# A change to a kernel

A Trainium2 kernel in raw Bass for eight cores. Each change is traced through the code before it is run; then its result is given, and at the end why.

## The inputs

From the reference program:

~~~python
D_MODEL = 1024
BATCH = 8
SEQ = 8192
DEPTH = 1
N_META = 16
BLOCK = 128
PAD = BLOCK - N_META
HG_HEADS = 4
HG_K = 128
HG_V = 128
HG_KW = HG_HEADS * HG_K
HG_VW = HG_HEADS * HG_V
SUB = 16
ATT_HEADS = 8
ATT_KV_HEADS = 2
HEAD_DIM = 64
ATT_QW = ATT_HEADS * HEAD_DIM
ATT_KVW = ATT_KV_HEADS * HEAD_DIM
WINDOW = 128
ROPE_THETA = 10000.0
N_BRANCH = 2
D_FF = ((-(-8 * D_MODEL // 3) + 255) // 256) * 256
EPS = 1e-5
ALPHA = (2.0 * DEPTH) ** 0.25
BETA = (8.0 * DEPTH) ** -0.25
SPLIT_SIZES = (HG_KW, HG_KW, HG_VW, HG_VW, ATT_QW, ATT_KVW, ATT_KVW, N_BRANCH * D_MODEL)
IN_W = sum(SPLIT_SIZES)
kernel_name = "hgrn2_swa_sink_hybrid_deepnorm"
def setup_inputs(seed: int = 0) -> dict:
    key = jax.random.key(seed)
    ks = jax.random.split(key, 18)
    f32 = jnp.float32
    nrm = lambda k, shape, s: jax.random.normal(k, shape, f32) * s
    return {
        "x": nrm(ks[0], (BATCH, SEQ, D_MODEL), 1.0),
        "meta_tokens": nrm(ks[1], (N_META, D_MODEL), 1.0),
        "ln_emb_g": 1.0 + nrm(ks[2], (D_MODEL,), 0.02),
        "ln_emb_b": nrm(ks[3], (D_MODEL,), 0.02),
        "w_in": nrm(ks[4], (DEPTH, D_MODEL, IN_W), D_MODEL ** -0.5),
        "hg_lower_bounds": nrm(ks[5], (DEPTH + 1, HG_KW), 0.1),
        "hg_norm_g": 1.0 + nrm(ks[6], (DEPTH, HG_V), 0.02),
        "attn_sinks": nrm(ks[7], (DEPTH, ATT_HEADS), 0.5),
        "w_branch_hg": nrm(ks[8], (DEPTH, HG_VW, D_MODEL), HG_VW ** -0.5),
        "w_branch_attn": nrm(ks[9], (DEPTH, ATT_QW, D_MODEL), ATT_QW ** -0.5),
        "w_out": nrm(ks[10], (DEPTH, D_MODEL, D_MODEL), BETA * D_MODEL ** -0.5),
        "ln1_g": 1.0 + nrm(ks[11], (DEPTH, D_MODEL), 0.02),
        "ln1_b": nrm(ks[12], (DEPTH, D_MODEL), 0.02),
        "w_ffn_in": nrm(ks[13], (DEPTH, D_MODEL, 2 * D_FF), D_MODEL ** -0.5),
        "w_ffn_out": nrm(ks[14], (DEPTH, D_FF, D_MODEL), BETA * D_FF ** -0.5),
        "ln2_g": 1.0 + nrm(ks[15], (DEPTH, D_MODEL), 0.02),
        "ln2_b": nrm(ks[16], (DEPTH, D_MODEL), 0.02),
    }
~~~

## The kernel

This version passes the check below. Parts that the changes do not touch are left out, as marked.

~~~python
import math
import numpy as np
import concourse.bass as bass
import concourse.mybir as mybir
from concourse.bass_utils import run_bass_kernel_spmd
F32 = mybir.dt.float32
BF16 = mybir.dt.bfloat16
U32 = mybir.dt.uint32
AF = mybir.ActivationFunctionType
ALU = mybir.AluOpType
D = 1024
SEQ = 8192
NTILES = SEQ // 128 + 1
# ... lines 14 to 22 left out
NT = SEQ // 128
NG = NT // 4
NE = NT // 8
# ... lines 26 to 35 left out
class Sems:
    def __init__(self, nc):
        s = nc.alloc_semaphore
        self.tr, self.mp, self.qf, self.s1 = s("pe_tr"), s("pe_meta"), s("pe_qf"), s("pe_s1")
# ... lines 40 to 57 left out
        self.rp, self.m12 = s("dve_rope"), s("dve_m12")
# ... lines 59 to 61 left out
        self.pset, self.sx, self.sy = s("pool_setup"), s("pool_sx"), s("pool_sy")
        self.pw, self.rsn, self.qk, self.mt = s("pool_pow"), s("pool_rsn"), s("pool_qk"), s("pool_mt")
        self.ws, self.bsc = s("pool_wsum"), s("pool_branch")
        self.pa, self.pb, self.g2 = s("pool_pa"), s("pool_pb"), s("pool_g2")
        self.pw2 = s("pool_pow2")
        self.x = [s("d_x%d" % i) for i in range(4)]
        self.hs = [s("d_hs%d" % i) for i in range(4)]
        self.hT = [s("d_hT%d" % i) for i in range(4)]
        self.qkT = [s("d_qkT%d" % i) for i in range(2)]
        self.kt = [s("d_kt%d" % i) for i in range(2)]
        self.vz = [s("d_vz%d" % i) for i in range(2)]
# ... lines 73 to 82 stand in the diff
        self.hl = [s("d_hl%d" % i) for i in range(3)]
        self.ha = [s("d_ha%d" % i) for i in range(3)]
        self.h1s = [s("d_h1s%d" % i) for i in range(3)]
        self.hA = [s("d_hA%d" % i) for i in range(4)]
        self.wr = [s("d_wr%d" % i) for i in range(6)]
        self.hr = [s("d_hr%d" % i) for i in range(3)]
        self.o = [s("d_o%d" % i) for i in range(2)]
        self.wfo, self.gb = s("d_wfo"), s("d_gb")
class Place:
    def __init__(self, nc, at):
        self.nc, self.at = nc, at
# ... lines 94 to 105 left out
def build():
# ... lines 107 to 115 left out
    w_v = din("w_v", [128, 8 * 512])
    w_hg = din("w_hg", [128, 8 * 512])
    w_aq = din("w_aq", [128, 8 * 512])
    w_akv = din("w_akv", [128, 8 * 256])
# ... lines 120 to 136 left out
    r_d = dint("r_scr", [NTILES * 128, D], F32)
    wqf_d = dint("wqf_bf", [4, 128, 2048], BF16)
# ... lines 139 to 141 left out
    rows = lambda d, t: d[t * 128:(t + 1) * 128, :]
# ... lines 143 to 146 left out
    rs = sb.many("rs", [128, 1], F32, 4)
# ... lines 148 to 153 left out
    waq = sb("waq", [128, 8, 512], BF16)
    wakv = sb("wakv", [128, 8, 256], BF16)
# ... lines 156 to 162 left out
    wst = sb("wst", [128, 4, 128], F32)
    wso = sb.many("wso", [128, 5, 128], BF16, 2)
    wv, whg = sb("wv", [128, 8, 512], BF16), sb("whg", [128, 8, 512], BF16)
# ... lines 166 to 191 left out
    wq = sb("wq", [128, 2048], BF16)
    hT = sb.many("hT", [128, 8, 512], BF16, 3)
    ogT = sb.many("ogT", [128, 4, 512], BF16, 2)
    aoT = sb.many("aoT", [128, 4, 512], BF16, 2)
    wg = sb.many("wg", [128, 2048], BF16, 2)
    wb = sb.many("wb", [128, 1024], BF16, 2)
    thG = sb.many("thG", [128, 1024], BF16, 2)
    m12 = sb("m12", [128, 1024], F32)
    mT = sb("mT", [128, 8, 512], BF16)
    xB = sb("xB", [128, D], F32)
    wo = sb("wo", [128, 8, 1024], BF16)
    p1_end = sb.at
    flat = lambda t: t[:].rearrange("p a b -> p (a b)")
# ... lines 205 to 211 stand in the diff
    h1b = sb.many("h1b", [128, D], BF16, 8)
    hA = sb.many("hA", [128, 8, 512], BF16, 2)
    sA = sb.many("sA", [128, 4, 512], BF16, 5)
    wr = sb.many("wr", [128, 2, 7, 128], BF16, 6)
    tA = sb.many("tA", [128, 512], F32, 2)
    tB = sb.many("tB", [128, 512], F32, 2)
    tC = sb.many("tC", [128, 512], F32, 2)
    gT = sb.many("gT", [128, 1024], BF16, NJ)
    wfo = sb("wfo", [128, NJ, 1024], BF16)
    zb = sb.many("zb", [128, D], F32, 2)
    G2, B2 = sb("G2", [128, D], F32), sb("B2", [128, D], F32)
    hr = sb.many("hr", [128, D], F32, 3)
    assert sb.at <= nc.sbuf_usable_end and p1_end <= nc.sbuf_usable_end
    ps = nc.alloc_psum_tensor("ps", [128, 8, 512], F32)
    bank = lambda p, k: ps[:, 2 * p + k, :]
    pair = lambda p: ps[:, 2 * p:2 * p + 2, :].rearrange("p a b -> p (a b)")
    S = Sems(nc)
    gs = lambda t: ((t - 1) // 4, (t - 1) % 4)
# ... lines 230 to 237 stand in the diff
    n_ln1 = lambda p: N_LN1 + p + 1
    tile1 = lambda p: 8 * (p // 8) + 1 + turn[p % 8]
# ... lines 240 to 247 stand in the diff
        def mm8(o, left, right):
            for c in range(8):
                i = e.matmul(o, left(c), right(c), start=(c == 0), stop=(c == 7))
            return i
        def wait_cast(a, b):
            for i in range(max(a, b - 4), b):
                e.wait_ge(S.cv[i % 4], cast_n(i))
        def transposes(t):
            g, s = gs(t)
            e.wait_ge(S.hbf, t)
            if t == 1:
                e.wait_ge(S.pset, 2)
            else:
                e.wait_ge(S.htc, t - 1)
            for c in range(8):
                i = e.matmul(pair(2)[:, c * 128:(c + 1) * 128], hbf[t % 2][:, c * 128:(c + 1) * 128], ident,
# ... lines 264 to 270 stand in the diff
            wait_cast(C_QF[h], C_QF[h] + 1)
            if h > 0:
                e.wait_ge(S.mA, 4 * h - 2)
# ... lines 274 to 280 stand in the diff
            e.wait_ge(S.mA, 18)
            for h in range(4):
                i = e.matmul(ps[:, 6, h * 128:(h + 1) * 128], ktok[0][M0:M1, h, :],
                             vb[0][M0:M1, h * 128:(h + 1) * 128], start=True, stop=True)
            i.then_inc(S.mp, 1)
        def qf(g, h):
            w = wq0[h] if g == 0 else wq
            if g == 0:
                wait_cast(C_QF[h], C_QF[h] + 1)
            else:
                e.wait_ge(S.wq, 16 * (4 * (g - 1) + h + 1))
            if h == 0:
                if g < 2:
                    e.wait_ge(S.htc, 4 * g + 4)
                else:
                    for s in range(4):
                        e.wait_ge(S.hT[s], 16 * (g - 1))
            for k in range(2):
                i = mm8(bank(P_QF[h], k), lambda c: w[:, c * 256 + k * 128:c * 256 + (k + 1) * 128],
                        lambda c: hT[g % 3][:, c, :])
            i.then_inc(S.qf, 1)
# ... lines 302 to 315 stand in the diff
        def fA(t):
            g, s = gs(t)
            e.wait_ge(S.dd, 4 * g + 4)
            e.wait_ge(S.mD if t == 1 else S.ta, 17 if t == 1 else t - 1)
            for h in range(4):
                i = e.matmul(ps[:, 6, h * 128:(h + 1) * 128], kd[g % 2][:, s, h, :], qd[g % 2][:, s, h, :], start=True,
                             stop=True)
            i.then_inc(S.fa, 1)
        def fo(t):
            g, s = gs(t)
# ... lines 326 to 343 left out
        def scores(t, which, sem):
            kt, kp = t % NQT, (t - 1) % NQT
            for h in range(2):
                for g in range(2):
# ... lines 348 to 355 left out
                    elif t == 1 and h == 1:
# ... lines 357 to 372 left out
        def pv(t):
# ... lines 374 to 379 left out
            for E, on, first in ((EX[i2], onesb, True), (EY[i2], onesm, False)):
                for h in range(2):
                    if first and h == 0 and not prev:
                        continue
                    v = (va[kt] if h else va[kp]) if first else (vy[:, kp, :] if h else vz[:, i2, :])
                    for g in range(2):
                        e.matmul(ps[g * 64:(g + 1) * 64, 4, h * 256:(h + 1) * 256], v[:, g * 64:(g + 1) * 64],
                                 Eh(E, g, h), start=first and h == (0 if prev else 1), stop=not first and h == 1,
                                 skip_group_check=True)
                for g in range(2):
                    i = e.matmul(ps[g * 64:(g + 1) * 64, 5, :], on[:], E[:, g, :], start=first, stop=not first)
            i.then_inc(S.pv, 1)
        def gate(g, c, p):
            e.wait_ge(S.wg[c % 2], 16 * ((8 * g + c) // 2 + 1))
            w = wg[c % 2]
# ... lines 395 to 407 left out
        def s5(t, p):
            g, s = gs(t)
            if t == 1:
                wait_cast(C_O, C_O + 8)
            if s == 0:
                e.wait_ge(S.mt, 8 * g + 8)
            for n in range(2):
                i = mm8(bank(p, n), lambda c: mT[:, c, s * 128:(s + 1) * 128], lambda c: wo[:, c, n * 512:(n + 1) * 512])
# ... lines 416 to 418 left out
        def branch_read(g, c):
            e.wait_ge(S.m12, 8 * g + c + 1)
# ... lines 421 to 432 left out
        for h in range(4):
# ... lines 434 to 436 left out
            qf(0, h)
# ... lines 438 to 441 left out
            elif h == 2:
                qf_read(0, 1)
            elif h == 3:
# ... lines 445 to 448 left out
        for s in range(4):
# ... lines 450 to 453 left out
            elif s == 1:
                s1_read(5)
            elif s == 2:
# ... lines 457 to 466 left out
            elif s == 1:
# ... lines 468 to 470 left out
            qf(1, s)
# ... lines 472 to 474 left out
            elif s == 3:
# ... lines 476 to 479 left out
        for G in range(1, NG):
# ... lines 481 to 496 left out
            if nxt:
                gate_read(g, 0)
                qf(G + 1, 0)
# ... lines 500 to 528 left out
            if nxt:
                qf(G + 1, 1)
# ... lines 531 to 555 left out
            if nxt:
                qf(G + 1, 2)
# ... lines 558 to 584 left out
            if nxt:
                qf(G + 1, 3)
# ... lines 587 to 636 left out
        def product(J, k, m, first):
            w = [wr[(2 * J + a) % 6] for a in range(2)]
            src = (sA[1], sA[0], hA[1], hA[0], sA[4], sA[3], sA[2])[m]
            c0 = 4 if m == 2 else 0
            for c in range(4):
                i = e.matmul(ps[:, 4 * (J % 2) + k, :], w[c // 2][:, c % 2, m, :], src[:, c0 + c, :],
                             start=first and c == 0, stop=(c == 3), skip_group_check=True)
            i.then_inc(S.pr, 1)
        for E in range(NE):
            for s in range(4):
                e.wait_ge(S.hA[s], 32 * (E + 1))
            for j in range(NJ):
# ... lines 649 to 656 left out
                elif E > 0:
# ... lines 658 to 672 left out
            for i8 in range(8):
# ... lines 674 to 679 left out
                elif i8 < 4:
# ... lines 681 to 692 left out
    def scalar(e):
        act = e.activation
        v3 = lambda a: a.rearrange("p (c t) -> p c t", c=8)
        def cast_h(t):
# ... lines 697 to 699 left out
            elif t > 10:
                g, s = gs(t - 2)
                e.wait_ge(S.hT[s], 16 * (g - 1))
            elif t > 2:
# ... lines 704 to 724 left out
        def vb_thg(t):
# ... lines 726 to 729 left out
            elif t == 2:
# ... lines 731 to 746 left out
                e.wait_ge(S.tm, t)
                if t > 2:
                    e.wait_ge(S.fo, t - 2)
                e.copy(out=Rbf[t % 2][:], in_=Tst[:]).then_inc(S.rbf, 1)
        def gate(g, c, p):
            if 8 * g + c > 1:
                e.wait_ge(S.m12, 8 * g + c - 1)
            else:
                e.wait_ge(S.htc, 8)
            for k in range(2):
# ... lines 757 to 772 stand in the diff
            n = 4 * g + h
            e.wait_ge(S.qf, n + 1)
            if n > 1:
                e.wait_ge(S.dd, n - 1)
            act(out=th[h % 2][:], in_=pair(P_QF[h]), func=AF.Tanh, scale=0.5).then_inc(S.th, 1)
        def log_f(g, h):
            e.wait_ge(S.th, 4 * g + h + 1)
            act(out=lnb[h % 2][:], in_=th[h % 2][:, 512:1024], func=AF.Ln, scale=cC2[:, h:h + 1],
                bias=c1m[:, h:h + 1]).then_inc(S.ln, 1)
        def decays(g, h):
# ... lines 783 to 807 left out
        e.copy(out=hm[M0:M1, :], in_=xB[M0:M1, :]).then_inc(S.mA, 1)
# ... lines 809 to 821 left out
        for h in range(4):
# ... lines 823 to 842 left out
            elif h == 1:
# ... lines 844 to 852 left out
        for G in range(NG):
            g = G - 1
            gates, nxt, norm = G > 0, G + 1 < NG, G + 2 < NG
            for s in range(4):
# ... lines 857 to 873 left out
                if norm:
                    if s < 2:
                        cast_h(t + 8)
                    elif s == 3:
# ... lines 878 to 882 left out
                if not nxt:
                    for p in (2 * s, 2 * s + 1):
                        e.wait_ge(S.hn, n_ln1(p))
# ... lines 886 to 924 left out
        def cast_h1(E, j):
            for m in steps(E, j):
                if m % 3 == 2:
                    p = 8 * (E + 1) + m // 3
                    k = turn[p % 8]
                    e.wait_ge(S.hn, n_ln1(p))
# ... lines 931 to 936 left out
        for E in range(NE):
# ... lines 938 to 958 left out
    def vector(e):
        tt, stt, ts = e.tensor_tensor, e.scalar_tensor_tensor, e.tensor_scalar
        v4 = lambda a: a.rearrange("p (j t) -> p j t", t=128)
        def ln_stats(n, b, G, r=slice(0, 128), eps=EPS):
# ... lines 963 to 970 left out
            ts(out=rs[k][r, :], in0=mv[k][r, 1:2], scalar1=eps, scalar2=None, op0=ALU.add).then_inc(S.ve, 1)
        def ln_centre(n, b, G, r=slice(0, 128)):
            k = n % 2
            stt(out=b[r, :], in0=b[r, :], scalar=mv[k][r, 0:1], in1=G[r, :], op0=ALU.subtract, op1=ALU.mult).then_inc(S.dl, 1)
        def ln_scale(n, b, B, r=slice(0, 128)):
# ... lines 976 to 978 left out
            stt(out=b[r, :], in0=b[r, :], scalar=rs[k][r, 0:1], in1=B[r, :], op0=ALU.mult, op1=ALU.add).then_inc(S.hn, 1)
# ... lines 980 to 988 left out
        def ln1_a(p):
# ... lines 990 to 992 left out
            ln_stats(n_ln1(p), h1[p % 3], G1, eps=EPS / (ALPHA * ALPHA))
# ... lines 994 to 1002 left out
        def mask_A(t):
# ... lines 1004 to 1006 left out
            elif t == 2:
# ... lines 1008 to 1070 left out
        def attend(t):
            g, s = gs(t)
            e.wait_ge(S.rd, t)
            if t == 5:
                e.wait_ge(S.hs[3], 32)
                e.wait_ge(S.hbf, 8)
            if g > 1 and s == 0:
                e.wait_ge(S.br, 8 * (g - 1))
            tt(out=aoT[g % 2][:, :, s * 128:(s + 1) * 128].rearrange("p j (h q) -> p h j q", q=64),
               in0=ps[:, 4, :].rearrange("p (h j q) -> p h j q", h=2, j=4),
               in1=rd[:].rearrange("p (h j q) -> p h j q", h=2, j=4), op=ALU.mult).then_inc(S.ao, 1)
        def rope_mults(src, nh, r):
            n = r.stop - r.start
            sv = src.rearrange("p (h d) -> p h d", d=64)
# ... lines 1085 to 1090 left out
        def rope(t):
            e.wait_ge(S.va, t)
            e.wait_ge(S.rt, 16 * t)
            if t > 1:
                e.wait_ge(S.qk, t - 1)
            else:
                e.wait_ge(S.mD, 2)
            rope_mults(pair(P_S1[gs(t)[1]])[:, 0:640], 10, slice(0, 128)).then_inc(S.rp, 1)
        def merge(g, c, p):
            n = 8 * g + c
            e.wait_ge(S.gt, 2 * n + 2)
# ... lines 1102 to 1107 stand in the diff
            stt(out=m12[:], in0=thG[c % 2][:], scalar=1.0, in1=pair(p), op0=ALU.add, op1=ALU.mult).then_inc(S.m12, 1)
        fill = lambda a, v: e.memset(a, v)
        flat2 = lambda b: b[:].rearrange("p a b -> p (a b)")
        fill(cneg[:], -0.5)
        fill(rs[0][:], 1.0)
        fill(ident, 1.0).then_inc(S.dset, 1)
        fill(rm[:], 1.0)
        fill(onesm[:], 0.0).then_inc(S.dset, 1)
        e.wait_ge(S.dset, 2)
        fill(rm[:, 0:512:128], 0.0)
        fill(onesm[0:M1, :], 1.0)
# ... lines 1119 to 1131 left out
        ln_stats(2, xB, Gemb, meta_rows)
        ln_centre(2, xB, Gemb, meta_rows)
        ln_scale(2, xB, Bemb, meta_rows)
# ... lines 1135 to 1183 left out
        for G in range(NG):
            g = G - 1
            gates, nxt, norm = G > 0, G + 1 < NG, G + 2 < NG
            for s in range(4):
# ... lines 1188 to 1192 left out
                elif not nxt:
                    ln1_a(2 * s)
                    ln_centre(n_ln1(2 * s), h1[(2 * s) % 3], G1)
# ... lines 1196 to 1199 left out
                elif not nxt:
                    ln_scale(n_ln1(2 * s), h1[(2 * s) % 3], B1)
                if gates and s == 1:
                    merge(g, 2, P_B[2])
                add_state(t)
                decay_state(t + 1)
                norm_o(t)
                if nxt:
                    q_swish(G + 1, s)
                else:
                    p = 2 * s + 1
                    ln1_a(p)
                    ln_centre(n_ln1(p), h1[p % 3], G1)
                    ln_scale(n_ln1(p), h1[p % 3], B1)
                if gates and s < 3:
# ... lines 1215 to 1223 stand in the diff
                    q_decay(G + 1, s)
        g = NG - 1
        for c in range(8):
            merge(g, c, (2, 3, 1, 0, 1, 0, 1, 3)[c])
            if c in (2, 3, 5, 6):
                if c == 2:
                    e.wait_ge(S.hg, NT)
                    e.wait_ge(S.fo, NT)
                    e.wait_ge(S.wso[0], 16 * (NU // 2))
                    e.wait_ge(S.wso[1], 16 * (NU // 2))
                    e.wait_ge(S.qkT[0], 16 * (NT // 2))
                    e.wait_ge(S.qkT[1], 16 * (NT // 2))
                half_sums(0, (2, 3, 5, 6).index(c))
        Q = lambda J, k: ps[:, 4 * (J % 2) + k, :]
        for E in range(NE):
            for j in range(NJ):
                J = NJ * E + j
                a, b = tA[J % 2], tB[J % 2]
                if E == 0 and j == 0:
                    e.wait_ge(S.ogT, 16 * NT)
# ... lines 1244 to 1250 stand in the diff
                e.wait_ge(S.pr, 7 * J + 6)
                e.wait_ge(S.b1, J + 1)
                tt(out=b[:], in0=b[:], in1=Q(J, 2), op=ALU.subtract).then_inc(S.b2, 1)
                e.wait_ge(S.pr, 7 * J + 7)
                tt(out=a[:], in0=Q(J, 0), in1=a[:], op=ALU.add).then_inc(S.a1, 1)
                e.wait_ge(S.a1, J + 1)
                tt(out=a[:], in0=a[:], in1=Q(J, 1), op=ALU.subtract).then_inc(S.a2, 1)
                e.wait_ge(S.sla, J + 1)
                if E > 0 and j == 0:
                    e.wait_ge(S.out, 8 * E)
                tt(out=gT[j][:, 0:512], in0=a[:], in1=Q(J, 1), op=ALU.mult).then_inc(S.g1, 1)
                for m in steps(E, j):
                    p = 8 * (E + 1) + m // 3
                    n, b_ = n_ln1(p), h1[p % 3]
                    if m % 3 == 0:
                        ln1_a(p)
                    elif m % 3 == 1:
# ... lines 1268 to 1270 left out
            for i8 in range(8):
# ... lines 1272 to 1286 left out
                ts(out=rs[k][:], in0=mv[k][:, 1:2], scalar1=EPS / (ALPHA * ALPHA), scalar2=None, op0=ALU.add).then_inc(S.ve2, 1)
                stt(out=z[:], in0=z[:], scalar=mv[k][:, 0:1], in1=G2[:], op0=ALU.subtract, op1=ALU.mult).then_inc(S.dl2, 1)
                if E + 1 < NE and i8 in (1, 3, 5, 6):
                    half_sums(E + 1, (1, 3, 5, 6).index(i8))
                e.wait_ge(S.pw2, i + 1)
                e.wait_ge(S.dl2, 3 * i + 3)
                stt(out=z[:], in0=z[:], scalar=rs[k][:, 0:1], in1=B2[:], op0=ALU.mult, op1=ALU.add).then_inc(S.hn2, 1)
    def gpsimd(e):
        tt = e.tensor_tensor
        def power(n):
            e.wait_ge(S.ve, n)
            if n == 1:
                e.wait_ge(S.dset, 1)
            tt(out=rs[n % 2][:], in0=rs[n % 2][:], in1=cneg[:, 0:1], op=ALU.pow).then_inc(S.pw, 1)
        def cast(i, dst, src):
# ... lines 1302 to 1314 stand in the diff
                cast(C_G + 3 * c + k, wgb_d[c, 64 * k:64 * k + 64, 0:2048], w_g[c, 64 * k:64 * k + 64, :])
            cast(C_G + 3 * c + 2, wgb_d[c, :, 2560:3072], w_ba[c])
        def scale_branch(h):
# ... lines 1318 to 1323 stand in the diff
        def select(E, h, p1, older, sem):
            v = E[0:p1, :, h * 256:(h + 1) * 256].rearrange("p g (j q) -> p g j q", q=64)
            i = e.affine_select(out=v, in_=v, pattern=[[0, 2], [0, 4], [-1 if older else 1, 64]], compare_op=ALU.is_ge,
                                fill=0.0, base=-1 if older else (64 if p1 == 128 else N_META),
                                channel_multiplier=1 if older else -1)
            if sem is not None:
                i.then_inc(sem, 1)
        def mask_x(t):
            e.wait_ge(S.ex, t)
            if t > 1:
# ... lines 1334 to 1343 left out
        def merge(g, c):
            n = 8 * g + c
            e.wait_ge(S.m12, n + 1)
            if n == 0:
                e.wait_ge(S.wbs, 128)
            if g > 0:
                e.wait_ge(S.s5, 4 * g)
            tt(out=mT[:, c, :], in0=m12[:, 0:512], in1=m12[:, 512:1024], op=ALU.add).then_inc(S.mt, 1)
        def rotate(t):
# ... lines 1353 to 1355 left out
            elif t == 2:
                e.wait_ge(S.tm0, 32)
            tt(out=qkr[t % 2][:], in0=t1[:], in1=t2[:], op=ALU.add).then_inc(S.qk, 1)
        def weight_sums(u):
            o = wso[u % 2]
            e.wait_ge(S.wst, 16 * (u + 1))
            if u > 1:
                e.wait_ge(S.wso[u % 2], 16 * (u // 2))
            tt(out=o[:, 0:2, :], in0=wst[:, 2:3, :].to_broadcast([128, 2, 128]), in1=wst[:, 1:4:2, :], op=ALU.add)
            tt(out=o[:, 2:4, :], in0=wst[:, 0:2, :], in1=wst[:, 2:4, :], op=ALU.subtract)
            tt(out=o[:, 4, :], in0=wst[:, 0, :], in1=wst[:, 3, :], op=ALU.add).then_inc(S.ws, 1)
        def cast_ffn(j, k):
            if k == 0:
                cast(C_FF + 3 * j, wfi_d[j, :, :, 640:896], w_fi[j, :, :, 256:512])
            else:
                cast(C_FF + 3 * j + k, wfo_d[j, k * 64 - 64:k * 64, :], w_fo[j, k * 64 - 64:k * 64, :])
        def add_mix(p):
# ... lines 1373 to 1382 stand in the diff
                e.wait_ge(S.pset, 1)
# ... lines 1384 to 1408 stand in the diff
            gates, nxt, norm = G > 0, G + 1 < NG, G + 2 < NG
            for s in range(4):
                t = 4 * G + s + 1
                if gates and s == 3:
                    merge(g, 7)
                if norm:
                    power(n_ln(t + 8))
                elif not nxt:
                    power(n_ln1(2 * s))
                mask_x(t)
                u = 8 * (G - 2) + 2 * s
                if 1 < G and u < NU:
                    weight_sums(u)
                    for k in ((0,), (1, 2))[s % 2]:
                        cast_ffn(u // 4, k)
# ... lines 1424 to 1430 stand in the diff
                    elif s == 2:
                        for k in range(8):
                            cast(C_O + k, wo[:, k, :], w_o[:, k * 1024:(k + 1) * 1024])
                if gates and s == 1:
                    merge(g, 2)
# ... lines 1436 to 1450 stand in the diff
                    add_mix(2 * s + 3)
                if G == NG - 2 and s == 3:
                    for p in range(3):
                        add_mix(p)
        for c in range(8):
            merge(NG - 1, c)
            if c == 3:
                add_mix(10)
        def gated(J):
            e.wait_ge(S.slc, J + 1)
            e.wait_ge(S.b2, J + 1)
            if J % NJ == 0 and J > 0:
# ... lines 1463 to 1469 stand in the diff
        for E in range(NE):
            for j in range(NJ):
                J = NJ * E + j
                if j > 0:
                    gated(J - 1)
                e.wait_ge(S.cpa, J + 1)
                e.wait_ge(S.cpc, J + 1)
                tt(out=tA[J % 2][:], in0=tA[J % 2][:], in1=tC[J % 2][:], op=ALU.add).then_inc(S.pa, 1)
# ... lines 1478 to 1487 stand in the diff
                        add_mix(p)
            gated(J)
            for i8 in range(8):
                i = 8 * E + i8
                e.wait_ge(S.ve2, i + 1)
                tt(out=rs[2 + i % 2][:], in0=rs[2 + i % 2][:], in1=cneg[:, 0:1], op=ALU.pow).then_inc(S.pw2, 1)
                if E + 2 < NE and i8 < 3:
                    add_mix(8 * (E + 2) + i8)
    def sync(e):
        load = lambda o, i, sem: e.dma_start(out=o, in_=i).then_inc(sem, 16)
        turned = lambda o, i, sem: e.dma_start_transpose(out=o, in_=i).then_inc(sem, 16)
        bc = lambda row: row.partition_broadcast(128)
        def wait_cast(a, b):
            for i in range(max(a, b - 4), b):
                e.wait_ge(S.cv[i % 4], cast_n(i))
        def load_x(t):
# ... lines 1504 to 1509 left out
            load(x0[k], rows(x, t - 1), S.x[k])
        def store_h(t):
            k, n = x_buf(t)
            e.wait_ge(S.hn, n_ln(t))
            load(rows(h_d, t), x0[k], S.hs[k])
        def load_rope(t):
            if t <= NT:
# ... lines 1517 to 1520 left out
                load(rt[:], rows(rope_t, t), S.rt)
# ... lines 1522 to 1526 left out
        def copy_v(t):
            if t <= NT:
# ... lines 1529 to 1533 left out
                load(vz[16:80, t % 2, :], va[t % NQT][0:64, :], S.vz[t % 2])
        def turn_k(t):
# ... lines 1536 to 1539 left out
            elif t == 2:
# ... lines 1541 to 1548 left out
            if g > 1 and s == 0:
                e.wait_ge(S.br, 8 * (g - 1))
            turned(ogT[g % 2][:, :, s * 128:(s + 1) * 128], og[:], S.ogT)
        def turn_h(t):
            g, s = gs(t)
            e.wait_ge(S.hbf, t)
            if g > 2:
                e.wait_ge(S.gk, 16 * (g - 2))
            turned(hT[g % 3][:, :, s * 128:(s + 1) * 128], hbf[t % 2][:], S.hT[s])
        def load_wq(n):
            g, h = n // 4 + 1, n % 4
# ... lines 1560 to 1567 stand in the diff
                if n < 8:
                    wait_cast(C_G + 3 * (n % 8), C_G + 3 * (n % 8) + 3)
                if n > 1:
# ... lines 1571 to 1577 stand in the diff
                if n < 8:
                    wait_cast(C_G + 3 * (n % 8), C_G + 3 * (n % 8) + 3)
                if n > 1:
                    e.wait_ge(S.br, n - 1)
                else:
                    e.wait_ge(S.wbs, 128)
# ... lines 1584 to 1590 stand in the diff
                    e.wait_ge(S.ws, u)
                load(wst[:].rearrange("p b n -> p (b n)"), w_fi[u // 4, :, u % 4, :], S.wst)
        def store_wso(u):
            if 0 <= u < NU:
                e.wait_ge(S.ws, u + 1)
                load(wfi_d[u // 4, :, u % 4, 0:640], wso[u % 2][:].rearrange("p b n -> p (b n)"), S.wso[u % 2])
        def store_branch(h):
            for cc in range(4):
                c = 4 * h + cc
                load(wgb_d[c, :, 2048:2560].rearrange("p (h n) -> p h n", h=4),
                     mT[:, 4 * h:4 * h + 4, cc * 128:(cc + 1) * 128], S.wbs)
        def load_branch(h):
            e.wait_ge(S.bsc, 2 * h) if h else e.wait_ge(S.mA, 1)
            load(xB[:], w_bh[h], S.xbh)
        def load_h(p):
            if p < 8 * NE:
# ... lines 1607 to 1615 left out
                load(h1[p % 3][:], rows(h_d, tile1(p)), S.hl[p % 3])
        def store_h1(p):
            e.wait_ge(S.hn, n_ln1(p))
            load(rows(h_d, tile1(p)), h1[p % 3][:], S.h1s[p % 3])
        def turn_h1(p):
# ... lines 1621 to 1628 left out
            elif p % 8 == 0:
# ... lines 1630 to 1632 left out
        def load_wr(J):
            if J < NJ * NE:
                if J > 2:
                    e.wait_ge(S.pr, 7 * (J - 2))
                for a in range(2):
                    q = (2 * J + a) % 6
                    load(wr[q][:].rearrange("p c m n -> p (c m n)"),
                         wfi_d[J % NJ, :, 2 * a:2 * a + 2, :].rearrange("p c n -> p (c n)"), S.wr[q])
        def load_hr(i):
# ... lines 1642 to 1645 left out
            load(hr[i % 3][:], rows(h_d, i + 1), S.hr[i % 3])
        def store_out(i):
            e.wait_ge(S.hn2, i + 1)
            load(rows(out, i), zb[i % 2][:], S.o[i % 2])
        load_x(1)
        load(Gemb[:], bc(ln_emb_g), S.gemb)
        load(Bemb[:], bc(ln_emb_b), S.gemb)
        load(lbw[:], hg_c, S.hgc)
        load(xB[M0:M1, :], meta, S.meta)
        load(rt[M0:M1, :], rope_t[PAD:128, :], S.meta)
# ... lines 1656 to 1658 left out
        load(am[:], amask, S.am)
        for p in (64, 96):
            load(snk[p:p + 1, :], sinks, S.snk)
        store_h(1)
        e.wait_ge(S.mA, 1)
        turned(hTm[:], hm[M0:M1, :], S.tm0)
        load_x(5)
        store_h(2)
        load_x(6)
        e.wait_ge(S.mD, 2)
        e.wait_ge(S.tm0, 16)
        turned(kTm[:], qkr[0][M0:M1, 0:128], S.tm0)
        load_rope(1)
# ... lines 1672 to 1678 stand in the diff
        for h in range(4):
            if h in (1, 2):
                wait_cast(C_QF[h], C_QF[h] + 1)
                load(wqf_d[h], wq0[h][:], S.qs)
            load_rope(h + 2)
            store_h(h + 5)
            if h == 0:
                load_x(9)
            turn_qk(h + 1)
# ... lines 1688 to 1694 stand in the diff
        e.wait_ge(S.dset, 12)
        for i in range(2):
            load(EY[i][97:98, :, :], EX[0][64:65, :, :], S.sl)
        load_wq(0)
        for G in range(NG):
            g = G - 1
            gates, nxt, norm = G > 0, G + 1 < NG, G + 2 < NG
            n = 8 * g
            for s in range(4):
                t = 4 * G + s + 1
                u = 8 * (G - 2) + 2 * s
                sums = G > 1 and u < NU
# ... lines 1707 to 1713 left out
                if gates and s == 1:
                    load_wg(n + 4)
                if gates and s == 3:
                    load_wg(n + 9)
# ... lines 1718 to 1724 left out
                if norm and s == 3:
                    turn_h(t + 5)
                    turn_h(t + 6)
                if gates and s == 3:
                    load_wb(n + 9)
                if gates and s == 1:
                    load_wb(n + 4)
                if sums:
                    store_wso(u)
                    load_wst(u + 1)
                if norm:
# ... lines 1736 to 1744 stand in the diff
                    else:
                        load_wg(n + (2, 5, 7)[s])
# ... lines 1747 to 1752 stand in the diff
                if gates and s == 3:
                    store_mix(t - 6)
                if norm and s == 3:
                    turn_h(t + 8)
                if sums:
                    store_wso(u + 1)
                    load_wst(u + 2)
                if G == 1 and s == 3:
                    load_wst(0)
                if not nxt:
                    load_h(2 * s + 3)
                if nxt:
                    load_wq(4 * G + s + 1)
                if gates and s < 3:
                    load_wb(n + (2, 5, 7)[s])
                    load_wb(n + (3, 6, 8)[s])
                if gates and s == 3:
                    store_mix(t - 5)
                if not nxt:
                    store_h1(2 * s + 1)
# ... lines 1773 to 1786 stand in the diff
                    load(B1[:], bc(ln1_b), S.gb)
                if G == NG - 2 and s == 3:
                    for p in range(3):
                        load_h(p)
        n = 8 * (NG - 1)
        store_mix(NT - 4)
        load_wg(n + 2)
        turn_h1(6)
        load_h(10)
        load_wg(n + 3)
        turn_h1(7)
        load_wb(n + 2)
        load_wb(n + 3)
        load_wg(n + 4)
# ... lines 1801 to 1805 left out
        e.wait_ge(S.wso[0], 16 * (NU // 2))
        e.wait_ge(S.wso[1], 16 * (NU // 2))
        wait_cast(C_FF + 3 * NJ - 4, C_FF + 3 * NJ)
        load_wr(0)
        load_wg(n + 5)
        load_wb(n + 4)
        load_wb(n + 5)
        load_wr(1)
        load_wg(n + 6)
        load_wg(n + 7)
        load_wr(2)
        load_wb(n + 6)
        load_wb(n + 7)
        for k in range(4):
            store_mix(NT - 3 + k)
        for E in range(NE):
            done = []
            for j in range(NJ + 2):
                J = NJ * E + j
                if 0 < j <= NJ:
# ... lines 1826 to 1832 stand in the diff
                        for k in range(2 * j - 2, 2 * j):
                            load(wfo[:, k, :], wfo_d[k], S.wfo)
                    if j == 13:
                        load(G2[:], bc(ln2_g), S.gb)
                        load(B2[:], bc(ln2_b), S.gb)
                if NJ - 4 <= j < NJ - 1:
                    load_hr(8 * E + j - (NJ - 4))
                if j > 0 and E + 1 < NE:
                    for m in steps(E, j - 1):
                        if m % 3 == 2:
                            store_h1(8 * (E + 1) + m // 3)
                if j > 1 and E + 1 < NE:
                    for m in steps(E, j - 2):
                        if m % 3 == 2:
                            load_h(8 * (E + 1) + m // 3 + 3)
            if E + 1 < NE:
# ... lines 1849 to 1874 left out
def _in_maps(inputs, cores):
    rope_t, amask = _const_tables()
    f = lambda a: np.ascontiguousarray(np.asarray(a, dtype=np.float32))
    def rows(w):
        k, n = w.shape[0] // 128, w.shape[1]
        return f(w.reshape(k, 128, n).transpose(1, 0, 2).reshape(128, k * n))
# ... lines 1881 to 1897 left out
    shared = {
# ... lines 1899 to 1901 left out
        "w_v": rows(hi), "w_hg": rows(hg), "w_aq": rows(aq), "w_akv": rows(np.concatenate([ak, av], axis=1)),
# ... lines 1903 to 1905 left out
        "w_o": rows(np.asarray(inputs["w_out"], dtype=np.float32)[0]),
# ... lines 1907 to 1925 left out
~~~

## The check

Each version is built for the chip and then run in the instruction-level simulator with its race detector on. The run must end, and the outputs must be finite and agree with the reference within bounds. A version can fail by a data race, a semaphore race, a deadlock, NaN or inf, wrong values, a read of memory that it has not written, or a refusal by the build. The simulator fills memory that was never written with NaN and refuses most reads of bytes that still belong to an earlier tile. The race detector takes semaphore waits and drains, with what follows from them, as order. Queue order serves between TensorE's matmuls and transposes, except in the row-tile case below; on another engine it does not order a compute instruction's write after an earlier compute instruction's read, whatever the distance. It also counts as data races, when nothing orders them, two engines on one PSUM bank and 32-partition quadrant, reads included; two matmuls from different row tiles of one tiling mode into one bank and quadrant; and two Pool instructions in which different Q7 cores both read or both write the same 16 partitions, the cores being counted from each operand's start partition. A wait on an engine's compute instruction covers its earlier compute instructions. Most reads of SBUF or PSUM bytes last written under another tensor's name are refused, padding included.

## Change 1, to the kernel above

~~~diff
--- before.py
+++ after.py
@@ -73,10 +73,10 @@
         self.ogT, self.wq, self.rt = s("d_ogT"), s("d_wq"), s("d_rt")
         self.wg = [s("d_wg%d" % i) for i in range(2)]
         self.wb = [s("d_wb%d" % i) for i in range(2)]
-        self.wst, self.rs = s("d_wst"), s("d_rs")
+        self.wst, self.rs = s("d_wst"), [s("d_rs%d" % i) for i in range(2)]
         self.wso = [s("d_wso%d" % i) for i in range(2)]
         self.cv = [s("d_cv%d" % i) for i in range(4)]
-        self.qs0, self.qs, self.xbh, self.wbs = s("d_qs0"), s("d_qs"), s("d_xbh"), s("d_wbs")
+        self.qs, self.xbh, self.wbs = s("d_qs"), s("d_xbh"), s("d_wbs")
         self.gemb, self.meta, self.hgc = s("d_gemb"), s("d_meta"), s("d_hgc")
         self.am, self.snk, self.sl = s("d_am"), s("d_snk"), s("d_sl")
         self.tm0 = s("d_meta_transposes")
@@ -205,7 +205,7 @@
     x0 = [xA[0][:], xA[1][:], flat(ogT[1]).bitcast(F32), flat(aoT[1]).bitcast(F32)]
     ident, hm = thG[0][:, 0:128], thG[1]
     snk, kdm = m12, A_sb[0]
-    wq0 = [wq, wg[0], wg[1], wq]
+    wq0 = [wq, wg[0], wg[1], flat(mT)[:, 0:2048]]
     sb = Place(nc, shared_end)
     G1, B1 = sb("G1", [128, D], F32), sb("B1", [128, D], F32)
     h1 = sb.many("h1", [128, D], F32, 3)
@@ -230,8 +230,8 @@
     n_ln = lambda t: 1 if t == 1 else t + 1
     N_LN1 = NT + 1
     half = lambda t, i: t[:, i * 512:(i + 1) * 512]
-    C_AKV, C_AQ, C_QF, C_V, C_HG = 0, 4, (8, 9, 14, 19), 10, 15
-    C_G, C_O, C_FF = 20, 44, 52
+    C_AKV, C_AQ, C_QF, C_V, C_HG = 0, 1, (2, 3, 4, 6), 5, 7
+    C_G, C_O, C_FF = 8, 32, 40
     N_CAST = C_FF + 3 * NJ
     cast_n = lambda i: 16 * (i // 4 + 1)
     turn = (0, 4, 1, 5, 2, 6, 3, 7)
@@ -240,8 +240,9 @@
     NU = 4 * NJ
     meta_rows = slice(M0, M1)
     mixb = [xB[:], flat(ogT[0]).bitcast(F32), flat(aoT[0]).bitcast(F32), flat(hT[1]).bitcast(F32)[:, 0:D]]
+    mix_buf = lambda t: mixb[t - (NT - 3)] if t > NT - 4 else xB[:] if t % 2 else m12[:]
     def steps(E, j):
-        return [m for m in range(24) if E + 1 < NE and (m * 20) // 24 + 1 == j]
+        return [m for m in range(24) if E + 1 < NE and m * 22 // 24 == j]
     def Eh(E, g, h):
         return E[:, g, h * 256:(h + 1) * 256]
     def tensor(e):
@@ -264,7 +265,7 @@
                              start=True, stop=True)
             i.then_inc(S.tr, 1)
         def meta_kv():
-            wait_cast(C_AKV, C_AKV + 4)
+            wait_cast(C_AKV, C_AKV + 1)
             e.wait_ge(S.tm0, 16)
             mm8(ps[M0:M1, 7, 0:256], lambda c: hTm[:, c, :], lambda c: wakv[:, c, :]).then_inc(S.mp, 1)
         def meta_f(h):
@@ -274,7 +275,7 @@
             w = wq0[h]
             mm8(ps[:, 6, 16 * h:16 * h + 16], lambda c: w[:, c * 256 + 128:c * 256 + 256], lambda c: hTm[:, c, :]).then_inc(S.mp, 1)
         def meta_state():
-            wait_cast(C_V, C_V + 4)
+            wait_cast(C_V, C_V + 1)
             e.wait_ge(S.mD, 3)
             mm8(ps[M0:M1, 7, :], lambda c: hTm[:, c, :], lambda c: wv[:, c, :]).then_inc(S.mp, 1)
             e.wait_ge(S.tm0, 48)
@@ -302,14 +303,14 @@
         def s1(t):
             g, s = gs(t)
             if t == 1:
-                wait_cast(C_AQ, C_AQ + 4)
+                wait_cast(C_AQ, C_AQ + 1)
             hTs = lambda c: hT[g % 3][:, c, s * 128:(s + 1) * 128]
             mm8(bank(P_S1[s], 0), hTs, lambda c: waq[:, c, :])
             mm8(bank(P_S1[s], 1)[:, 0:256], hTs, lambda c: wakv[:, c, :]).then_inc(S.s1, 1)
         def vhg(t):
             g, s = gs(t)
             if t == 1:
-                wait_cast(C_HG, C_HG + 4)
+                wait_cast(C_HG, C_HG + 1)
             hTs = lambda c: hT[g % 3][:, c, s * 128:(s + 1) * 128]
             mm8(bank(P_VHG[s], 0), hTs, lambda c: wv[:, c, :]).then_inc(S.v, 1)
             mm8(bank(P_VHG[s], 1), hTs, lambda c: whg[:, c, :]).then_inc(S.hg, 1)
@@ -757,16 +758,13 @@
                 e.wait_ge(S.gk, 2 * (8 * g + c) + k + 1)
                 act(out=half(thG[c % 2], k), in_=bank(p, k), func=AF.Tanh, scale=0.5).then_inc(S.gt, 1)
         def mix(t, p):
-            if t <= NT - 4:
-                if t > 1:
-                    e.wait_ge(S.rs, 16 * (t - 1))
-                else:
-                    e.wait_ge(S.bsc, 8)
-                o = xB[:]
-            else:
-                if t == NT - 3:
-                    e.wait_ge(S.rs, 16 * (t - 1))
-                o = mixb[t - (NT - 3)]
+            if t == 1:
+                e.wait_ge(S.bsc, 8)
+            elif 2 < t <= NT - 2:
+                e.wait_ge(S.rs[t % 2], 16 * ((t - 1) // 2))
+            if t % 2 == 0 and t < NT - 2:
+                e.wait_ge(S.mt, 8 * ((t - 1) // 4) + 8)
+            o = mix_buf(t)
             e.wait_ge(S.s5, t)
             act(out=o, in_=pair(p), func=AF.Copy, scale=0.5 / ALPHA).then_inc(S.mx, 1)
         def tanh_qf(g, h):
@@ -1102,6 +1100,8 @@
             e.wait_ge(S.br, n + 1)
             if n > 0:
                 e.wait_ge(S.mt, n)
+                if c == 0 and g > 0:
+                    e.wait_ge(S.rs[0], 32 * g)
             else:
                 e.wait_ge(S.aset, 8)
                 e.wait_ge(S.dset, 12)
@@ -1215,9 +1215,9 @@
                     merge(g, (0, 3, 5)[s], P_B[(0, 3, 5)[s]])
                 if nxt:
                     scan(G + 1, s)
+                attend(t)
                 if gates and s < 3:
                     merge(g, (1, 4, 6)[s], P_B[(1, 4, 6)[s]])
-                attend(t)
                 if nxt:
                     k_decay(G + 1, s)
                     rope(t + 4)
@@ -1244,7 +1244,8 @@
                     e.wait_ge(S.pv, NT)
                 if E == 0 and j == 12:
                     e.wait_ge(S.gk, 16 * NG)
-                    e.wait_ge(S.rs, 16 * NT)
+                    for k in range(2):
+                        e.wait_ge(S.rs[k], 8 * NT)
                 e.wait_ge(S.pr, 7 * J + 4)
                 e.wait_ge(S.pb, J + 1)
                 tt(out=b[:], in0=Q(J, 3), in1=b[:], op=ALU.add).then_inc(S.b1, 1)
@@ -1302,13 +1303,7 @@
             if i > 3:
                 e.wait_ge(S.cv[i % 4], 16 * (i // 4))
             e.dma_start(out=dst, in_=src).then_inc(S.cv[i % 4], 16)
-        def cast_part(first, t, src, ncol, k):
-            cast(first + k, t[:, 2 * k:2 * k + 2, :].rearrange("p c n -> p (c n)"),
-                 src[:, 2 * k * ncol:2 * (k + 1) * ncol])
         def cast_qf(h):
-            if h == 3:
-                e.wait_ge(S.qf, 1)
-                e.wait_ge(S.qs0, 16)
             cast(C_QF[h], wq0[h][:], w_qf[h])
         def cast_gate(c):
             for k in range(2):
@@ -1318,6 +1313,8 @@
             e.wait_ge(S.xbh, 16 * (h + 1))
             if h == 0:
                 e.wait_ge(S.dset, 4)
+                e.wait_ge(S.qf, 4)
+                e.wait_ge(S.qs, 64)
             for k in range(2):
                 e.tensor_scalar(out=mT[:, 4 * k + h, :], in0=xB[:, 512 * k:512 * k + 512], scalar1=lbw[:, 8:9],
                                 scalar2=None, op0=ALU.mult).then_inc(S.bsc, 1)
@@ -1373,10 +1370,12 @@
             t = tile1(p)
             e.wait_ge(S.hl[p % 3], 16 * (p // 3 + 1))
             if p % 8 == 0:
-                e.wait_ge(S.rs, 16 * (p + 8))
+                for k in range(2):
+                    e.wait_ge(S.rs[k], 8 * (p + 8))
             e.dma_start(out=h1[p % 3][:], in_=rows(r_d, t), accum_op=ALU.add).then_inc(S.ha[p % 3], 16)
-        for k in range(4):
-            cast_part(C_AKV, wakv, w_akv, 256, k)
+        cast(C_AKV, flat(wakv), w_akv)
+        cast(C_AQ, flat(waq), w_aq)
+        cast_qf(0)
         e.wait_ge(S.dset, 1)
         for k in range(2):
             if k:
@@ -1384,25 +1383,18 @@
             a = 1 - 2 * k
             e.affine_select(out=ident, in_=ident, pattern=[[-a, 128]], compare_op=ALU.is_ge, fill=0.0, base=0,
                             channel_multiplier=a).then_inc(S.pset, 1)
-        for k in range(4):
-            cast_part(C_AQ, waq, w_aq, 512, k)
+        cast_qf(1)
         power(1)
         power(2)
-        cast_qf(0)
         power(3)
-        cast_qf(1)
+        cast_qf(2)
         power(4)
-        for k in range(4):
-            cast_part(C_V, wv, w_v, 512, k)
+        cast(C_V, flat(wv), w_v)
         power(5)
-        cast_qf(2)
+        cast_qf(3)
+        cast(C_HG, flat(whg), w_hg)
         for h in range(4):
             power(h + 6)
-            if h < 3:
-                for k in ((0,), (1, 2), (3,))[h]:
-                    cast_part(C_HG, whg, w_hg, 512, k)
-            if h == 2:
-                cast_qf(3)
             rotate(h + 1)
         for G in range(NG):
             g = G - 1
@@ -1424,7 +1416,8 @@
                 mask_y(t)
                 if G == 0:
                     cast_gate((0, 1, 2, 4)[s])
-                    scale_branch(s)
+                    if s < 2:
+                        scale_branch(2 * s)
                 elif G == 1:
                     if s < 2:
                         cast_gate(s + 6)
@@ -1436,15 +1429,18 @@
                 if not nxt and s > 0:
                     add_mix(2 * s + 2)
                 norm_o(t)
-                if G == 0 and s > 1:
-                    cast_gate(2 * s - 1)
-                if 1 < G and u < NU:
-                    weight_sums(u + 1)
+                if G == 0:
+                    if s > 1:
+                        cast_gate(2 * s - 1)
+                    else:
+                        scale_branch(2 * s + 1)
                 if not nxt:
                     power(n_ln1(2 * s + 1))
                 if gates and s < 3:
                     merge(g, (0, 3, 5)[s])
                     merge(g, (1, 4, 6)[s])
+                if 1 < G and u < NU:
+                    weight_sums(u + 1)
                 if nxt:
                     rotate(t + 4)
                 else:
@@ -1463,7 +1459,8 @@
                 e.wait_ge(S.out, 8 * (J // NJ))
             if J == 12:
                 e.wait_ge(S.gk, 16 * NG)
-                e.wait_ge(S.rs, 16 * NT)
+                for k in range(2):
+                    e.wait_ge(S.rs[k], 8 * NT)
             tt(out=gT[J % NJ][:, 512:1024], in0=tC[J % 2][:], in1=tB[J % 2][:], op=ALU.mult).then_inc(S.g2, 1)
         e.wait_ge(S.ogT, 16 * NT)
         e.wait_ge(S.pv, NT)
@@ -1478,10 +1475,9 @@
                 e.wait_ge(S.cpb, J + 1)
                 e.wait_ge(S.pa, J + 1)
                 tt(out=tB[J % 2][:], in0=tB[J % 2][:], in1=tA[J % 2][:], op=ALU.add).then_inc(S.pb, 1)
-                for m in steps(E, j):
-                    p = 8 * (E + 1) + m // 3
+                for m in steps(E, j - 1):
                     if m % 3 == 0:
-                        power(n_ln1(p))
+                        power(n_ln1(8 * (E + 1) + m // 3))
                 for m in steps(E, j + 2):
                     p = 8 * (E + 1) + m // 3
                     if m % 3 == 0 and p % 8 > 2:
@@ -1560,8 +1556,7 @@
             if g < NG:
                 e.wait_ge(S.qf, 4 * g + h)
                 if n == 0:
-                    e.wait_ge(S.qs0, 16)
-                    e.wait_ge(S.qs, 48)
+                    e.wait_ge(S.qs, 64)
                 load(wq[:], wqf_d[h], S.wq)
         def load_wg(n):
             if n < 8 * NG:
@@ -1571,7 +1566,7 @@
                     e.wait_ge(S.gk, 2 * n - 2)
                 else:
                     e.wait_ge(S.qf, 4)
-                    e.wait_ge(S.qs, 48)
+                    e.wait_ge(S.qs, 64)
                 load(wg[n % 2][:], wgb_d[n % 8, :, 0:2048], S.wg[n % 2])
         def load_wb(n):
             if n < 8 * NG:
@@ -1584,7 +1579,7 @@
                 load(wb[n % 2][:], wgb_d[n % 8, :, 2048:3072], S.wb[n % 2])
         def store_mix(t):
             e.wait_ge(S.mx, t)
-            load(rows(r_d, t), xB[:] if t <= NT - 4 else mixb[t - (NT - 3)], S.rs)
+            load(rows(r_d, t), mix_buf(t), S.rs[t % 2])
         def load_wst(u):
             if u < NU:
                 if u > 0:
@@ -1672,7 +1667,7 @@
         store_h(3)
         load_x(7)
         wait_cast(C_QF[0], C_QF[0] + 1)
-        load(wqf_d[0], wq[:], S.qs0)
+        load(wqf_d[0], wq[:], S.qs)
         store_h(4)
         load_x(8)
         load_branch(0)
@@ -1688,7 +1683,7 @@
             if h < 2:
                 copy_v(h + 1)
         wait_cast(C_QF[3], C_QF[3] + 1)
-        load(wqf_d[3], wq[:], S.qs)
+        load(wqf_d[3], wq0[3], S.qs)
         e.wait_ge(S.mD, 16)
         e.wait_ge(S.tm0, 32)
         turned(ktok[0][:], kdm[:].rearrange("p h t -> p (h t)"), S.tm0)
@@ -1736,9 +1731,8 @@
                     store_h(t + 8)
                 elif not nxt:
                     store_h1(2 * s)
-                if G == 0:
-                    if s < 3:
-                        load_branch(s + 1)
+                if G == 0 and s < 2:
+                    load_branch(2 * s + 1)
                 if gates:
                     if s == 3:
                         store_mix(t - 7)
@@ -1747,6 +1741,19 @@
                 if gates and s < 3:
                     load_wg(n + (3, 6, 8)[s])
                 turn_og(t)
+                if G == 0 and s == 0:
+                    load_branch(2)
+                elif G == 0 and s == 1:
+                    load_branch(3)
+                    load_wg(0)
+                elif G == 0 and s == 2:
+                    e.wait_ge(S.bsc, 8)
+                    store_branch(0)
+                    store_branch(1)
+                    load_wg(1)
+                elif G == 0:
+                    load_wb(0)
+                    load_wb(1)
                 if norm and s == 3:
                     turn_h(t + 7)
                     load_x(t + 9)
@@ -1773,14 +1780,6 @@
                     if s > 0:
                         turn_h1(2 * s - 2)
                         turn_h1(2 * s - 1)
-                if G == 0 and s == 3:
-                    e.wait_ge(S.bsc, 8)
-                    store_branch(0)
-                    store_branch(1)
-                    load_wg(0)
-                    load_wg(1)
-                    load_wb(0)
-                    load_wb(1)
                 if G == NG - 2 and s == 2:
                     e.wait_ge(S.hn, N_LN1)
                     load(G1[:], bc(ln1_g), S.gb)
@@ -1826,7 +1825,8 @@
                     load_wr(J + 2)
                 if E == 0:
                     if j == 0:
-                        e.wait_ge(S.rs, 16 * NT)
+                        for k in range(2):
+                            e.wait_ge(S.rs[k], 8 * NT)
                         e.wait_ge(S.s5, NT)
                         e.wait_ge(S.mt, 8 * NG)
                     if 0 < j <= NJ // 2:
~~~

### Trace

**Step 1. The hunks, in order.**
- Sems: `rs` becomes two semaphores by tile parity, and `qs0` is gone.
- `wq0[3]` moves from `wq` to `flat(mT)[:, 0:2048]`.
- Cast numbers shrink: AKV 0, AQ 1, QF (2, 3, 4, 6), V 5, HG 7, G 8, O 32, FF 40.
- `mix_buf` is new: `xB` for odd tiles, `m12` for even ones, `mixb` for the last four. `steps` now uses `m * 22 // 24 == j`.
- Tensor: `wait_cast` ranges shrink to one.
- Scalar `mix`: new waits on `rs[t % 2]` and `mt`.
- Vector `merge`: waits `rs[0] >= 32 * g` at c = 0. `attend` goes ahead of a merge. The phase-2 wait covers both `rs`.
- Pool: whole-tensor casts, new order, `cast_qf(3)` loses its waits, `scale_branch(0)` gains `qf` 4 and `qs` 64. `scale_branch` runs two per trip, `weight_sums(u + 1)` moves, and `power` follows `steps(E, j - 1)`.
- Sync: `qs` counts to 64. `load_branch`, `store_branch`, `load_wg` and `load_wb` are rearranged inside G = 0. `store_mix` uses the parity semaphore.

**Step 2. Cast numbering.** Pool issues AKV, AQ, QF0, QF1, QF2, V, QF3, HG, that is 0, 1, 2, 3, 4, 5, 6, 7, in order. The gates follow as c = 0, 1, 2, 3, 4, 5, 6, 7, numbers 8 to 31, then O at 32 to 39. Cast 4 waits `cv[0] >= 16`, so casts on one semaphore stay serial. Each single `wait_cast` names the cast that now fills the whole weight. A casting DMA belongs on the Pool queue, where these are. Consistent.

**Step 3. `wq0[3]` in `mT`.** Cast 6 writes `mT` first, under that name. Readers are the tensor engine up to `qf(0, 3)` and `load(wqf_d[3], wq0[3], S.qs)`. The next writer is `scale_branch(0)`, which now has `e.wait_ge(S.qf, 4)` and `e.wait_ge(S.qs, 64)`. Four stores add 16 each to `qs`: 64. Every `qs` wait asks for the full 64. Dropping the `cast_qf(3)` waits is right, since `wq` is no longer overwritten there. `load_wq(0)` waits `qf` 4 and `qs` 64. Where `meta_f(3)` is called is not printed. All four stores are issued before the G loop, so Pool at G = 0, s = 0 cannot block for ever on them.

**Step 4. `mix` in `m12`.** Tile 2 writes `m12` after `mt >= 8`, so all Pool reads of group 0 are over. Tile 4 waits `rs[0] >= 16 * (3 // 2) = 16`: tile 2 has been stored. `merge(1, 0)` waits `rs[0] >= 32`: tiles 2 and 4. `merge(15, 0)` waits 480, thirty even tiles, up to 60. Tile 61 waits `rs[1] >= 480`, tiles 1 to 59. The totals of 8 * 64 = 512 match 32 tiles per parity, and `add_mix(8)` waits 128 on each, eight tiles per parity. Stores on one semaphore are serial up to tile 62, and later ones meet only the 512 waits. The line that issues the fourth store of a group lies in left-out lines, so its place before the next merge cannot be shown.

**Step 5. `steps`.** D_FF is 2816 and NJ is 22 by the formula, if NJ counts 128-row blocks. m = 0 and 1 give j = 0, m = 2 gives 1, m = 12 and 13 give 11, m = 23 gives 21. Pool runs `power` one trip late: m = 0 at j = 1, m = 21 (j = 19) at j = 20, all inside the loop. The scale at m = 2 sits at vector j = 1 after `g1`, and Pool at j = 1 reaches `power` after `pb` without needing that scale. `add_mix` for p % 8 = 3 is m = 9, j = 8, issued at Pool j = 6; its `load_h` goes out at sync j = 3. No cycle.

**Step 6. `weight_sums(u + 1)` after two merges.** Sync at s = 0 blocks in `store_wso(u + 1)` until Pool has merged 0 and 1. Those need `wb` n and n + 1, loaded in the two trips before. At s = 1, merges 3 and 4 need `load_wb(n + 4)`, printed earlier in that trip. This closes.

**Step 7. Branch loads at G = 0. How many loads reach `xB`?** By hand:
- Before the loop: `load_branch(0)`; `xbh` reaches 16.
- s = 0: `load_branch(2 * s + 1)` is `load_branch(1)`; then `turn_og(1)`; then `if G == 0 and s == 0: load_branch(2)`.
- s = 1: `load_branch(2 * s + 1)` is `load_branch(3)`; then `turn_og(2)`; then `elif G == 0 and s == 1: load_branch(3)`.

`load_branch(3)` is issued twice, five loads in all, and `xbh` ends at 80 where the scales expect 64.

**Step 8. Is the second load 3 ordered with anything?** Its wait is `e.wait_ge(S.bsc, 2 * h)`, that is `bsc >= 6`, already met by the first load 3. The first load writes all of `xB`, and the second writes the same bytes. Sync waits on no `xbh` between them.

Could `turn_og(2)` supply the order? Its waits are partly left out, but Pool calls `norm_o(t)` at s = 1 before `scale_branch(2 * s + 1)`, the only printed waiter for `xbh >= 64`. So what `turn_og(2)` needs from norming tile 2 is available before that wait, and no order on the first load follows. The Trainium skill's page on DMA states that two DMAs through the same engine are not ordered: a later one may complete while an earlier write is unfinished. Two writes of `xB` are thus unordered.

**Step 9. What else meets the extra load.** `scale_branch(3)` reads `xB` after `xbh >= 64`, while the second load may be writing it; sync waits `bsc >= 8` only at s = 2. `mix(1)` writes `xB` after `bsc >= 8` with no wait on `xbh` 80. The wait for 64 can in addition be met by increments of either load 3, which the same page warns of for two DMAs sharing one semaphore: a semaphore race by the same cause.

**Step 10. The rest of that hunk.** `load_wg(0)` at s = 1 waits its casts, `qf` 4 and `qs` 64. `store_branch` at s = 2 waits `bsc >= 8`, which Pool reaches in s = 1. Both are sound.

**Step 11. Weighing.** The certain fault on every schedule is the doubled `load_branch(3)`. The overlapping write of `xB` begins before that DMA's own increments land, so the memory conflict should be met ahead of the `xbh` one. The bytes are equal, so wrong values are less likely to be the first sign. A data race on `xB` is forecast, with a semaphore race on `xbh` as the nearest alternative.

Verdict before the run: it fails with a data race (chance of passing: 4 in 100).

### Result

The version failed with a data race.

~~~text
RaceCondition: Single-core race (core 0)
WRITE(xB_148) without proper synchronization with prior op READ(xB_148) which is Pool instruction #51, but this WRITE is only synchronized with Pool instructions through #50. The current op is SDMA packets on HWDGE queue of SP (qSPDynamicHW) engines 0,1,2,3,4,5,6,7,8,9,10,11,12,13,14,15 (#62 on engine 0).
Prior Instruction I-34688 :  PL TensorScalarPtr out=[dt.bfloat16@mT_147_set+1536:[[4096, 128], [1, 512]]] in=[dt.float32@xB_148_set:[[1024, 128], [1, 512]], dt.float32@lbw_86_set+8:[[9, 128], [1, 1]]] op0=AluOpType.mult reverse0=False op1=AluOpType.bypass reverse1=False apply_transpose=False is_tensor_scalar_addr=False is_scalar_tensor_tensor=False is_tensor_tensor_scan=False negate_second_output=False  update:S[pool_branch]++1
Current Instruction I-38595 :  SP DMACopy out=[dt.float32@xB_148_set:[[1024, 128], [1, 1024]]] in=[dt.float32@w_bh_set+393216:[[1024, 128], [1, 1024]]] queue=qSPDynamicHW mode=Copy oob_is_err=True cce_op=AluOpType.bypass single_packet=False ant_dge_precooked=True  update:S[d_xbh]+=16
~~~

## Trying a fix

Steps 7 and 8 found this. The current DMA's offset `w_bh` + 393216 is 3 * 131072, so it is `load_branch(3)`, the repeated one. Prior Pool instruction #51 writes `mT` + 1536, so it is `scale_branch(3)`; `bsc >= 6` reaches only #50. The later call goes.

~~~diff
--- before.py
+++ after.py
@@ -1745,5 +1745,4 @@
                     load_branch(2)
                 elif G == 0 and s == 1:
-                    load_branch(3)
                     load_wg(0)
                 elif G == 0 and s == 2:
~~~

Loads 0 to 3 are each issued once, so `xbh` ends at 64 and each reload of `xB` follows the previous scaling through `bsc`. `scale_branch(2)` precedes `norm_o(2)` on Pool, and the remaining load 3 does not wait on `turn_og(2)`. `mix(1)` waits `bsc` 8, which now covers every load. The remaining risk is a fault that this one hid, such as the left-out store placement around `m12`. Chance of passing: 88 in 100.

The patched version passed the check.

The run confirms that dropping the later `load_branch(3)` cures the fault in the simulator (the patched version was not run on a chip). It adds no wait and gives up nothing of the change. Keeping the later call and limiting `load_branch(2 * s + 1)` to s = 0 is another place, untested. "`bsc >= 6` reaches only #50" is inexact: that count covers the sixth scale, and `norm_o(t)` stands between it and #51. Step 9, not 7 or 8, named the reported pair.

## Why change 1 failed

The deciding rule comes from the check: a write by one queue is ordered after another engine's read only by semaphore waits and drains, with what follows from them, so each refill of `xB` needs such an order after the last scale that reads it. Before the change `load_branch(s + 1)` issued each load once, and `bsc >= 2 * h` covered every earlier reader.

On a chip the reported pair rewrites identical bytes, so that read should keep its values once the first load 3 has landed; the extra load's increments can meet `xbh >= 64` before that. No printed wait asks for `xbh` 80.

The trace in hindsight. The forecast of a data race on `xB` was right. Step 7 decided it by counting the loads, and step 9 named the reported pair. Steps 8 and 11 put the write against the first load 3 in front; the message names the read instead and does not settle that other pair.

Step 4 is false for the last two groups: "lies in left-out lines" does not hold for group 14, whose fourth store, tile 60, is the printed `store_mix(NT - 4)`, nor for group 15, whose tile 64 is stored by the printed `store_mix(NT - 3 + k)`; for groups 0 to 13 it does rest on left-out lines. Step 5 rested on an assumed NJ of 22. The `xbh` doubt of step 9 goes with the extra load: the patched version issues four loads, which give exactly 64.

To carry over. When a change moves loads of one shared buffer between loop arms, list every issued load by trip and argument, check that the total matches the semaphore count its readers expect, and check that each load waits for the last read before it.
